# A change to a kernel

A Trainium2 kernel in Tile. Each change is traced through the code before it is run; then its result is given, and at the end why.

## The inputs

From the reference program:

~~~python
D_MODEL = 1024
BATCH = 1
SEQ = 2048
DEPTH = 1
CHUNK = 64
N_META = 16
D_MIX = D_MODEL
HEAD_DIM = 64
LRU_WIDTH = D_MIX // 4
LRU_HEADS = LRU_WIDTH // HEAD_DIM
CONV_A = 4
LRU_C = 8.0
FOX_WIDTH = D_MIX // 2
FOX_HEADS = FOX_WIDTH // HEAD_DIM
Q_BLOCK = 128
RWKV_WIDTH = D_MIX - LRU_WIDTH - FOX_WIDTH
RWKV_HEADS = RWKV_WIDTH // HEAD_DIM
W_RANK = 64
A_RANK = 64
G_RANK = 128
V_RANK = 32
GN_EPS = 64e-5
A_COLS = 2 * LRU_WIDTH
B_COLS = 3 * FOX_WIDTH + FOX_HEADS
C_COLS = 3 * RWKV_WIDTH + W_RANK + A_RANK + G_RANK
D_IN = A_COLS + B_COLS + C_COLS
C_SPLITS = (RWKV_WIDTH, 2 * RWKV_WIDTH, 3 * RWKV_WIDTH, 3 * RWKV_WIDTH + W_RANK, 3 * RWKV_WIDTH + W_RANK + A_RANK)
D_FF = 2816
CONV_F = 3
EPS = 1e-6
kernel_name = "hybrid_lru_fox_rwkv7_stream_block"
~~~

The reference program's inputs, by name, type and shape:

~~~text
x: float32 [1, 2048, 1024]
meta_tokens: float32 [16, 1024]
norm_mix_pre: float32 [1, 1024]
norm_mix_post: float32 [1, 1024]
norm_ffn_pre: float32 [1, 1024]
norm_ffn_post: float32 [1, 1024]
w_in: float32 [1, 1024, 3080]
w_out: float32 [1, 1024, 1024]
lru_conv_w: float32 [1, 4, 256]
lru_conv_b: float32 [1, 256]
lru_gate_a_w: float32 [1, 4, 64, 64]
lru_gate_a_b: float32 [1, 256]
lru_gate_x_w: float32 [1, 4, 64, 64]
lru_gate_x_b: float32 [1, 256]
lru_lambda: float32 [1, 256]
fox_f_bias: float32 [1, 8]
rwkv_mu: float32 [1, 1024]
rwkv_w0: float32 [1, 256]
rwkv_w_up: float32 [1, 64, 256]
rwkv_a0: float32 [1, 256]
rwkv_a_up: float32 [1, 64, 256]
rwkv_g_up: float32 [1, 128, 256]
rwkv_v0: float32 [0, 256]
rwkv_v_down: float32 [0, 256, 32]
rwkv_v_up: float32 [0, 32, 256]
rwkv_k_k: float32 [1, 256]
rwkv_k_a: float32 [1, 256]
rwkv_r_k: float32 [1, 4, 64]
rwkv_ln_w: float32 [1, 256]
rwkv_ln_b: float32 [1, 256]
ffn_up: float32 [1, 1024, 5632]
ffn_conv: float32 [1, 3, 5632]
ffn_down: float32 [1, 2816, 1024]
~~~

## The kernel

This version passes the check below. Parts that the changes do not touch are left out, as marked.

~~~python
from contextlib import ExitStack, nullcontext
import concourse.bass as bass
import concourse.tile as tile
from concourse import mybir
from concourse.masks import make_identity
from concourse._compat import with_exitstack
F32 = mybir.dt.float32
F32R = mybir.dt.float32r
BF16 = mybir.dt.bfloat16
I32 = mybir.dt.int32
AF = mybir.ActivationFunctionType
ALU = mybir.AluOpType
AX = mybir.AxisListType
PSUM = bass.MemoryType.PSUM
DRAM = bass.MemoryType.DRAM
P = 128
D = 1024
KD = D // P
META = 16
SEQ = 2048
T = SEQ + META
EPS = 1e-6
PAD = 64
A_ROWS = 512
C_ROWS = 1024
FF = 2816
NFF = FF // P
class Core:
    def __init__(self, tc, ctx):
# ... lines 30 to 34 left out
        self.const = ctx.enter_context(tc.tile_pool(name="const", bufs=1))
        self.ident = self.const.tile([P, P], F32, name="ident")
        make_identity(nc, self.ident[:])
        self.flip = 0
        self.root = self.apart = False
        self.turns = 0
    def n(self, s):
        self.uid += 1
        return f"{s}_{self.uid}"
    def evac(self, out, src):
        self.flip ^= 1
        if self.flip:
            self.acted = self.nc.scalar.activation(out, src, AF.Copy)
        else:
            self.nc.vector.tensor_copy(out, src)
# ... lines 50 to 55 left out
def rsqrt(nc, y, x, t):
    stt = nc.vector.scalar_tensor_tensor
    nc.vector.tensor_scalar(y.bitcast(I32), x.bitcast(I32), -0.5, RSQRT_SEED, op0=ALU.mult, op1=ALU.add)
    for _ in range(3):
# ... lines 60 to 62 left out
def rstd_from(nc, v, ss, width, apart=False):
# ... lines 64 to 68 left out
    for _ in range(3):
# ... lines 70 to 81 left out
    nc.vector.reciprocal(y, y)
    return y
def rstd_of(core, v, src, width, junk):
    ss = v[:, 4:5]
    if core.root:
        half = width // 2
        sums = ss, v[:, 5:6]
        for i, acc in enumerate(sums):
            cs = slice(half * i, half * i + half)
            core.nc.scalar.activation(junk[:, cs], src[:, cs], AF.Square, accum_out=acc)
# ... lines 92 to 107 stand in the diff
        ps = psum.tile([P, 4, P], F32, tag="mm", name=core.n("pst"))
        for k in range(4):
            nc.tensor.transpose(
                ps[:, k, :rows], xt[:rows, (k0 + k) * P : (k0 + k + 1) * P], core.ident[:rows, :rows]
            )
        ks = slice(k0, k0 + 4)
        for hi, lo, c, r0, n in pieces:
            ds_, ss_ = slice(c, c + n), slice(r0, r0 + n)
            nc.scalar.activation(hi[:, ks, ds_], ps[:, :, ss_], AF.Copy)
            nc.vector.tensor_tensor(lo[:, ks, ds_], ps[:, :, ss_], hi[:, ks, ds_], op=ALU.subtract)
def split_load(core, pool, raws, src, shape, tag):
    hi = pool.tile(shape, F32R, tag=tag + "h", name=core.n(tag + "h"))
    lo = pool.tile(shape, F32R, tag=tag + "l", name=core.n(tag + "l"))
    load_parts(core, raws, src, hi[:], lo[:])
    return hi, lo
def load_parts(core, raws, src, hi, lo):
    pool, tag, bufs = raws
    raw = pool.tile(list(hi.shape), F32, tag=tag, name=core.n("raw"), bufs=bufs)
    core.loaded = core.nc.sync.dma_start(raw[:], src)
    core.rounded = core.nc.scalar.activation(hi, raw[:], AF.Copy)
    core.nc.vector.tensor_tensor(lo, raw[:], hi, op=ALU.subtract)
def mm3(nc, out, ah, al, bh, bl, first, last, more=False):
    nc.tensor.matmul(out, ah, bh, start=first, stop=False, skip_group_check=more)
    nc.tensor.matmul(out, ah, bl, start=False, stop=False, skip_group_check=more)
    nc.tensor.matmul(out, al, bh, start=False, stop=last, skip_group_check=more)
def w_in_tokens(part):
# ... lines 134 to 140 stand in the diff
        n = sum(r for _, r in tl)
# ... lines 142 to 153 stand in the diff
def w_in_weights(core, pools, w_in, c0, scr, part):
    if part == 0:
        src = w_in[:, c0 : c0 + P].rearrange("(k p) c -> p k c", p=P)
        pair = split_load(core, pools["w"], (pools["nt"], "nt_x", None), src, [P, KD, P], "w")
    else:
        core.turns += part == 2
        pl, tags = (pools["nt"], ("nt_x", "nt_x")) if core.turns % 4 > 1 else (pools["w"], ("wh", "wl"))
        pair = [pl.tile([P, KD, P], F32R, tag=tag, name=core.n(s)) for s, tag in zip(("wh", "wl"), tags)]
    for t, kept in zip(pair, w_in_kept(scr, c0)):
        t = t[:].rearrange("p k c -> p (k c)").bitcast(F32)
        core.loaded = core.nc.sync.dma_start(*((kept, t) if part == 0 else (t, kept)))
    return pair
def w_in_step(core, pools, psum, weights, block, kind, c0, scr):
    nc = core.nc
    wh, wl = weights
    st = pools["st"]
    t0, n, tl, hi, lo = block
    ps = psum.tile([P, 512], F32, tag="mm", name=core.n("psp"))
    for k in range(KD):
        mm3(nc, ps[:, :n], wh[:, k], wl[:, k], hi[:, k], lo[:, k], k == 0, k == KD - 1)
    if kind in ("q", "k"):
        sc = 0.125 if kind == "q" else 1.0
        r0 = c0 - (512 if kind == "q" else 1024)
        oh = st.tile([P, 400], F32R, tag="sth", name=core.n("sth"))
        ol = st.tile([P, 400], F32R, tag="stl", name=core.n("stl"))
        core.acted = nc.scalar.activation(oh[:, :n], ps[:, :n], AF.Copy, scale=sc)
        nc.vector.scalar_tensor_tensor(ol[:, :n], ps[:, :n], sc, oh[:, :n], op0=ALU.mult, op1=ALU.subtract)
        nc.sync.dma_start(scr[kind + "h"][r0 : r0 + P, t0 : t0 + n], oh[:, :n].bitcast(F32))
        nc.sync.dma_start(scr[kind + "l"][r0 : r0 + P, t0 : t0 + n], ol[:, :n].bitcast(F32))
        return
    o = st.tile([P, 400], F32, tag="sth", name=core.n("stp"))
    core.evac(o[:, :n], ps[:, :n])
    if kind != "v":
        r0 = c0 if kind == "a" else c0 - 2056 + A_ROWS
        nc.sync.dma_start(scr["p"][r0 : r0 + P, PAD + t0 : PAD + t0 + n], o[:, :n])
        return
    def turn():
        r0 = c0 - 1536
        pt = psum.tile([P, 4, P], F32, tag="mm", name=core.n("psv"))
        for i, (s, rows) in enumerate(tl):
            nc.tensor.transpose(pt[:rows, i], o[:, s - t0 : s - t0 + rows], core.ident[:])
        ot = st.tile([P, 4, P], F32, tag="stv", name=core.n("stv"))
        i0 = 0
        if tl[0][1] < P:
            s, rows = tl[0]
            core.evac(ot[:rows, 0], pt[:rows, 0])
            nc.sync.dma_start(scr["v"][s : s + rows, r0 : r0 + P], ot[:rows, 0])
            i0 = 1
        m = len(tl)
        core.evac(ot[:, i0:m], pt[:, i0:m])
        s = tl[i0][0]
        nc.sync.dma_start(
            scr["v"][s : s + P * (m - i0), r0 : r0 + P].rearrange("(j p) c -> p j c", p=P), ot[:, i0:m]
        )
    return turn
def w_in_gate(core, pools, psum, w_in, blocks, scr, part):
    nc = core.nc
    c0 = 2048
    w = pools["w"].tile([P, KD, P], F32R, tag="wh", name=core.n("fw"))
    flat, kept = w[:].rearrange("p k c -> p (k c)").bitcast(F32), w_in_kept(scr, 3 * D)[0]
    if part == 0:
        raw = pools["st"].tile([P, KD, 8], F32, tag="stv", name=core.n("fraw"))
        nc.sync.dma_start(raw[:], w_in[:, c0 : c0 + 8].rearrange("(k p) c -> p k c", p=P))
        nc.vector.memset(w[:].bitcast(F32), 0.0)
        nc.scalar.activation(w[:, :, 0:8], raw[:], AF.Copy)
        nc.vector.tensor_tensor(w[:, :, 32:40], raw[:], w[:, :, 0:8], op=ALU.subtract)
        nc.sync.dma_start(kept, flat)
    else:
        nc.sync.dma_start(flat, kept)
    for t0, n, tl, hi, lo in blocks:
        ps = psum.tile([P, 512], F32, tag="mm", name=core.n("psf"))
        for k in range(KD):
            nc.tensor.matmul(ps[:, :n], w[:, k], hi[:, k], start=k == 0, stop=False)
            nc.tensor.matmul(ps[:, :n], w[:, k], lo[:, k], start=False, stop=k == KD - 1)
        a = pools["st"].tile([8, 400], F32, tag="sth", name=core.n("fa"))
        nc.scalar.activation(a[:, :n], ps[32:40, :n], AF.Copy)
# ... lines 230 to 239 stand in the diff
    def step(*args):
        after = w_in_step(core, pools, psum, *args, scr)
# ... lines 242 to 248 stand in the diff
            yield block is blocks[-1]
    last = [(w_in_weights(core, pools, w_in, c0, scr, part), kind, c0) for kind, c0 in units[-2:]]
    for block in blocks:
        for w, kind, c0 in last:
            step(w, block, kind, c0)
            yield kind == "q" and c0 == last[-1][2]
def scratch(tc, ctx, core):
    dr = ctx.enter_context(tc.tile_pool(name="scr", bufs=1, space=DRAM))
    scr = {
        "p": dr.tile([A_ROWS + C_ROWS, PAD + T], F32, name="scr_p"),
        "v": dr.tile([T, 512], F32, name="scr_v"),
        "f": dr.tile([8, T], F32, name="scr_f"),
        "ch": dr.tile([8, T], F32, name="scr_ch"),
        "cl": dr.tile([8, T], F32, name="scr_cl"),
        "den": dr.tile([8, T], F32, name="scr_den"),
        "rden": dr.tile([8, T], F32, name="scr_rden"),
        "mix": dr.tile([D, T], F32, name="scr_mix"),
        "h": dr.tile([T, D], F32, name="scr_h"),
        "ff": dr.tile([FF, SEQ], F32, name="scr_ff"),
# ... lines 268 to 273 stand in the diff
    for s in ("qh", "ql", "kh", "kl"):
        scr[s] = dr.tile([512, T], F32, name="scr_" + s)
    return scr
NH = 8
NKT = 17
NEG = -1e30
KHALF = META + 8 * P
MAX_CUTS = [0, 400, 912, 1424, 1936, 2064]
def attn_consts(core):
    nc = core.nc
    c = core.const
    core.future = c.tile([META, META], F32, name="future")
    core.futureb, core.identb = (c.tile([P, P], BF16, name=s) for s in ("futureb", "identb"))
# ... lines 287 to 291 left out
    nc.vector.tensor_copy(core.identb[:], core.ident[:])
    core.ones_row = c.tile([1, P], F32, name="ones_row")
    nc.vector.memset(core.ones_row[:], 1.0)
    core.ccol = c.tile([P, NKT, NH], F32, name="ccol")
    nc.vector.memset(core.ccol[:], 0.0)
    core.cref = c.tile([P, NKT, NH], F32, name="cref")
    core.ncref = c.tile([1, NKT, NH], F32, name="ncref")
    core.ctail = c.tile([NH, META], F32, name="ctail")
    nc.vector.memset(core.ctail[:], 0.0)
    core.ones_col = c.tile([P, 1], F32R, name="ones_col")
    nc.vector.memset(core.ones_col[:].bitcast(F32), 1.0)
    core.ones_64 = c.tile([META, 64], F32, name="ones_64")
    nc.vector.memset(core.ones_64[:], 1.0)
    core.ones_8 = c.tile([NH, 1], F32, name="ones_8")
    nc.vector.memset(core.ones_8[:], 1.0)
def gate_block(core, R, f_bias, scr, tl):
    nc = core.nc
    t0, n = tl[0][0], sum(r for _, r in tl)
    if t0 == 0:
        core.fb = core.const.tile([NH, 1], F32, name="fb")
# ... lines 312 to 321 left out
    nc.vector.tensor_tensor(x, x, a, op=ALU.subtract)
# ... lines 323 to 332 left out
    nc.scalar.activation(ch, c, AF.Copy, scale=-1.0)
    nc.vector.scalar_tensor_tensor(cl, c, -1.0, ch, op0=ALU.mult, op1=ALU.subtract)
# ... lines 335 to 337 left out
    ps = R.pe()
    for i in range(full):
        nc.tensor.transpose(ps[:, NH * i : NH * i + NH], call[:, P * i : P * i + P], core.ident[:NH, :NH])
    js = slice(j0, j0 + full)
    nc.vector.tensor_copy(core.ccol[:, js].rearrange("p j h -> p (j h)"), ps[:, : NH * full])
    if t0 + n == T:
        ps = R.pe()
        nc.tensor.transpose(ps[:META, :NH], call[:, P * full :], core.ident[:NH, :NH])
        nc.vector.tensor_copy(core.ccol[:META, NKT - 1], ps[:META, :NH])
        js = slice(j0, j0 + full + 1)
    ps = R.pe()
# ... lines 349 to 353 left out
    nc.scalar.activation(core.ncref[:, js].rearrange("p j h -> p (j h)"), ps[0:1, :w], AF.Copy, scale=-1.0)
class Attn:
    ONES = 1
    def __init__(self, core, pool, psum, more, scr):
        self.core, self.pool, self.psum, self.more, self.scr = core, pool, psum, more, scr
# ... lines 359 to 364 left out
        for i in range(self.AHEAD + 1):
# ... lines 366 to 381 left out
    def fixed(self, q, k, ones):
        if q is not None:
# ... lines 384 to 386 left out
        if k is not None:
            self.nc.gpsimd.memset(k[64:128].bitcast(F32), 0.0)
            self.nc.gpsimd.memset(k[64 : 64 + ones].bitcast(F32), 1.0)
    def next(self, s):
        self.turn[s] = (self.turn[s] + 1) % len(self.ring[s])
        return self.ring[s][self.turn[s]]
    def t(self, shape, tag, dt=F32, bufs=2):
        return self.pool.tile(shape, dt, tag=tag, name=self.core.n(tag), bufs=bufs)
    def ps(self, tag, bufs):
        return self.psum.tile([P, 512], F32, tag=tag, name=self.core.n(tag), bufs=bufs)
# ... lines 397 to 401 left out
    def keys(self, h, nt):
        nc, scr = self.nc, self.scr
        n = META + P * (nt - 1)
        r = slice(64 * h, 64 * h + 64)
# ... lines 406 to 410 left out
        else:
            (k1, v1), k2 = self.next("k"), self.next("k2")
# ... lines 413 to 427 left out
        nc, core, scr = self.nc, self.core, self.scr
        k1, k2, v1 = keys
        r = slice(64 * h, 64 * h + 64)
        t0, n, ref = META + 512 * b, 512, 4 * b
# ... lines 432 to 443 left out
        for i, (qo, rows, prior) in enumerate(qt):
# ... lines 445 to 460 left out
        ps = self.mx()
# ... lines 462 to 475 left out
    def meta(self, pool):
        nc, core, scr = self.nc, self.core, self.scr
# ... lines 478 to 485 left out
        for t, r0, src in ((k2, 0, "kh"), (q3, 0, "qh"), (k1, 0, "kh"), (k1, 64, "kl"), (q1, 0, "qh"), (q1, 64, "qh"), (q2, 0, "ql")):
# ... lines 487 to 493 left out
        ps = eight(self.mx(), META)
# ... lines 495 to 507 left out
        ps = self.mx()
# ... lines 509 to 511 left out
        ps = eight(self.mx(), META)
# ... lines 513 to 534 left out
    def pieces(b):
        ends = [META + P * (4 * b + i + 1) for i in range(4)]
        return sum(sum(a < e for a in MAX_CUTS[:-1]) for e in ends)
    def weights(self, h, b, keys, queries, fill):
        nc, core, scr = self.nc, self.core, self.scr
        k1, k2, v1 = keys
        q1, q2, bias = queries
        t0, n = META + 512 * b, 512
# ... lines 543 to 549 left out
        def group_scores(group):
            nonlocal done
            out = []
            for jj in range(0, len(group), 2):
# ... lines 554 to 557 left out
                for j, rows, c0, mw, mo in group[jj : jj + 2]:
                    w, ks = n - c0, P * j
# ... lines 560 to 573 left out
        def group_values(group, ps_, start, end):
# ... lines 575 to 578 left out
            for i, ((p, _), (j, rows, c0, mw, mo)) in enumerate(zip(ps_, group)):
                at = 64 * (i % 2)
                with core.tc.issue_after(self.scored.ins):
                    mm = nc.tensor.matmul(
# ... lines 583 to 669 left out
    AHEAD = 2
# ... lines 671 to 690 left out
        for i, step in enumerate(ready):
# ... lines 692 to 695 left out
        for _ in self.beside:
# ... lines 697 to 699 left out
def columns(core, pool, psum, vecs, name, out=None):
# ... lines 701 to 704 left out
    at = 0
    rows = pool.tile([P, P], F32, tag="colrows", name=core.n("rows"))
# ... lines 707 to 730 left out
def rwkv_consts(core, pool, psum, w):
# ... lines 732 to 762 left out
    ps = psum.tile([P, 512], F32, tag="ae", bufs=1, name=core.n("psspr"))
# ... lines 764 to 795 left out
    k["st"] = c.tile([P, 5, 2, 64], F32, name="rstate")
# ... lines 797 to 803 left out
class Rwkv:
# ... lines 805 to 810 left out
        self.core, self.pool, self.dpool, self.psum, self.epsum = core, pool, dpool, psum, epsum
        self.scr, self.k = scr, k
# ... lines 813 to 816 left out
    def ps(self):
        return self.psum.tile([P, 512], F32, tag="at", name=self.core.n("rps"), bufs=2)
    def pe(self):
        return self.epsum.tile([P, 512], F32, tag="ae", name=self.core.n("eps"), bufs=1)
    def raw(self, row, c0, c1):
        raw = self.t([P, 2, 260], "raw", bufs=2)[:, :, : c1 - c0]
        self.nc.sync.dma_start(raw, self.scr["p"][row : row + 2 * P, c0:c1].rearrange("(p r) t -> r p t", p=2))
        return raw
    def mixed(self, row, col, c0, n, outs):
        nc, k = self.nc, self.k
        raw = self.raw(C0R + row, c0 - 1, c0 + n)
# ... lines 828 to 832 left out
    def block(self, b):
# ... lines 834 to 836 left out
        c0 = PAD + self.start(b)
# ... lines 838 to 854 left out
        for rows, s, out in ((slice(0, 64), "w0_h", sig), (slice(64, 128), "a0_h", av)):
# ... lines 856 to 865 left out
        ps = self.pe()
# ... lines 867 to 884 left out
        ps = both(self.pe())
# ... lines 886 to 905 left out
        ps = self.pe()[:, : 2 * n]
# ... lines 907 to 910 left out
    def chunks(self, b, nch, sg, rav, bk, wc, bon):
        nc, k, core = self.nc, self.k, self.core
# ... lines 913 to 918 left out
        for c0 in range(0, m2, 4):
# ... lines 920 to 977 left out
        xt, xr, u1, x1 = (xu[0:64, i] for i in range(4))
# ... lines 979 to 1046 left out
        gt, rp = self.t([P, m2, CH], "gt"), rav[:, :, 0]
# ... lines 1048 to 1060 left out
        st = k["st"]
        nc.vector.tensor_copy(st[:, 0], st[:, 4])
        gain = self.ps().rearrange("p (c a t) -> p c a t", a=2, t=64)
# ... lines 1064 to 1087 left out
        on = og[:R_, 0:4].rearrange("p j t -> p (j t)")[:, : 256 * ntl].rearrange("p (q a t) -> p q a t", a=2, t=P)
        fo = og[:, 8:12].rearrange("p j t -> p (j t)")[:, : 2 * CH * nch].rearrange("p (a t) -> p a t", a=2)
        sm = self.t([P, 4, ntl * 2, 2], "gsm")
        mean, ss, r1, t0 = (sm[:R_, i] for i in range(4))
# ... lines 1092 to 1141 left out
        t0 = self.start(b) + a
# ... lines 1143 to 1186 left out
def lru_block(core, R, scr, k, b):
    nc = core.nc
    t0 = max(0, Rwkv.start(b))
    n = min(T, Rwkv.start(b + 1)) - t0
    c0 = PAD + t0
    tt = nc.vector.tensor_tensor
    stt = nc.vector.scalar_tensor_tensor
    def tl(s):
        return R.t([P, 256], s, bufs=2 if s == "lu" else 1)[:, :n]
    def raw(row, a):
# ... lines 1197 to 1206 left out
        ps = R.pe()
# ... lines 1208 to 1236 left out
class Banks:
    def __init__(self, core, pools):
        self.core, self.pools, self.wide, self.turn = core, pools, False, -1
    def next(self):
        if not self.wide:
            pool, tag, n = self.pools[-2]
        else:
            self.turn += 1
            ring = [p for p in self.pools for _ in range(p[2])]
            pool, tag, n = ring[self.turn % len(ring)]
        return pool.tile([P, 512], F32, tag=tag, name=self.core.n("pswo"), bufs=n)
def w_out_split(core, pool, w_out, scr):
    for k in range(KD):
        raw = pool.tile([P, D], F32, tag="nt_x", name=core.n("raw"))
# ... lines 1251 to 1253 left out
        hi, lo = (pool.tile([P, D], F32R, tag="nt_x", name=core.n("wo")) for _ in range(2))
# ... lines 1255 to 1261 left out
def w_out_load(core, pool, scr):
    nc = core.nc
    wh = pool.tile([P, KD, D], F32R, tag="woh", name="woh", bufs=1)
    wl = pool.tile([P, KD, D], F32R, tag="wol", name="wol", bufs=1)
# ... lines 1266 to 1269 left out
def w_out_tile(core, pool, psum, scr, w, x, meta, gain, s, rows, v, after=()):
    nc = core.nc
    wh, wl = w
# ... lines 1273 to 1276 left out
        for ins in after:
            order.enter_context(core.tc.issue_after(ins.ins))
        load_parts(core, (pool, "wr", 1), mixed, mh[:, :, :rows], ml[:, :, :rows])
    xt = pool.tile([P, D], F32, tag="wx", name=core.n("wx"))
# ... lines 1281 to 1283 left out
        ps = psum.next()
# ... lines 1285 to 1288 left out
    junk = pool.tile([P, D], BF16, tag="jk", name=core.n("jk"), bufs=1)
# ... lines 1290 to 1307 left out
        core.finished = nc.vector.tensor_tensor(x[:rows, cs], x[:rows, cs], y, op=ALU.add)
# ... lines 1309 to 1313 left out
        nc.scalar.activation(junk, y, AF.Square, accum_out=acc)
# ... lines 1315 to 1325 left out
HK = KD // 2
SUPERS = 3
# ... lines 1328 to 1332 left out
def ffn_fetch(core, pool, scr, s, rows):
    xt = pool.tile([P, D], F32, tag="nt_x", name=core.n("xt"))
    t0 = s + META - HALO
    core.nc.sync.dma_start(xt[:rows], scr["h"][t0 : t0 + rows, :])
    return xt
def ffn_norm(core, psum, xt, s, rows, rs, gain, quarters, sup, after=nullcontext):
# ... lines 1339 to 1341 left out
    for half in range(2):
        ps = psum.tile([P, 4, P], F32, tag="mm", name=core.n("pst"))
        for k in range(HK):
            k0 = P * (HK * half + k)
# ... lines 1346 to 1360 left out
def ffn_sums(core, q, after=nullcontext):
# ... lines 1362 to 1367 left out
def split(core, hi, lo, src, eng=None):
    core.nc.scalar.activation(hi, src, AF.Copy)
    (eng or core.nc.vector).tensor_tensor(lo, src, hi, op=ALU.subtract)
def ffn_operand(core, pools, q, i):
    core.slot = (getattr(core, "slot", -1) + 1) % len(pools)
# ... lines 1373 to 1407 left out
class UpWeights:
    def __init__(self, core, raws, ring, w_up, scr, j, sup):
        self.core, self.raws, self.ring, self.w_up, self.scr, self.j = core, raws, ring, w_up, scr, j
        self.own = sup == 0 and j not in EARLY
        self.raw = {s: self.load(s) for s in ("g0", "v0", "v1", "g1")} if self.own else {}
    def new(self):
        return self.raws.tile([P, HK, P], F32, tag="uq", name=self.core.n("uq"))
    def load(self, s):
        raw, j = self.new(), self.j
        if s in SUMS:
            src = self.kept(s)
        else:
            r0, c0 = 512 * int(s[1]), FF * (s[0] == "v") + P * j
            src = self.w_up[r0 : r0 + 512, c0 : c0 + P].rearrange("(k p) c -> p k c", p=P)
# ... lines 1422 to 1426 left out
    def operand(self, i):
        core, s = self.core, OPERANDS[i][0]
        if not self.own:
            raw = self.load(s)
        elif s in SUMS:
            x, y, op = SUM_OF[s]
            raw = self.raw[s] = self.raw["v0"] if s == "s3" else self.new()
            core.nc.gpsimd.tensor_tensor(raw[:], self.raw[x][:], self.raw[y][:], op=op)
            core.nc.sync.dma_start(self.kept(s), raw[:])
        else:
            raw = self.raw[s]
# ... lines 1438 to 1454 left out
def ffn_up(core, raws, ring, pool, banks, w_up, cw, scr, between, tokens):
# ... lines 1456 to 1458 left out
    units = [(sup, j) for sup in range(SUPERS) for j in range(NFF)]
    ahead = UpWeights(core, raws, ring, w_up, scr, 0, 0)
    ws, xs, own = [], [], ahead
# ... lines 1462 to 1468 left out
        core.taken = nc.scalar.activation(y[:, :n], src[:, 2 : n + 2], AF.Copy, scale=cw[:, 88 + cc : 89 + cc])
# ... lines 1470 to 1477 left out
        core.pooled = nc.gpsimd.tensor_tensor(v[:, :n], g[:, :n], v[:, :n], op=ALU.mult)
        nc.sync.dma_start(scr["ff"][P * j : P * j + P, b0 : b0 + n], v[:, :n])
    for at, (sup, j) in enumerate(units):
# ... lines 1481 to 1485 left out
        if more:
            ahead = UpWeights(core, raws, ring, w_up, scr, *units[at + 1][::-1])
        ws_next, bank = [], {}
        turn ^= 1
        for i, (name, (_, _, at_)) in enumerate(PRODUCTS.items()):
            w, x = ws[i], xs[i]
            first = at_ not in bank
# ... lines 1493 to 1527 left out
            else:
                src = ps
                if not more:
                    src = s("ga")
                    nc.scalar.activation(src, ps, AF.Copy)
                va = conv(src, 1, j, n[0])
                ending(ga, va, j, b0[0], n[0])
        ws = ws_next
DOWN_PRODUCTS = {
# ... lines 1537 to 1544 left out
def down_operands(core, raw, slot, w_down, scr, k, some=range(len(DOWN_PRODUCTS))):
    out, of = [], list(DOWN_PRODUCTS.values())
    for i in some:
        s, t = of[i][1], raw()
        if s in DOWN_SUMS:
            a = 512 * DOWN_SUMS.index(s)
            src = scr["ds"][k, :, a : a + 512]
        else:
            r0, c0 = P * (2 * k + int(s[1])), 512 * (s[0] == "r")
            src = w_down[r0 : r0 + P, c0 : c0 + 512]
        core.nc.sync.dma_start(t, src)
# ... lines 1556 to 1559 left out
class Down:
    def __init__(self, core, spool, fpool, rpool, epool, psum, scr, gain, out):
        self.core, self.spool, self.fpool, self.rpool, self.epool, self.psum = core, spool, fpool, rpool, epool, psum
        self.scr, self.gain, self.out = scr, gain, out
    def side(self, k, pair):
        core, nc = self.core, self.core.nc
        u = self.fpool.tile([P, 8, P], F32, tag="u", name=core.n("u"))
        src = self.scr["ff"][2 * P * k : 2 * P * (k + 1), 2 * P * pair : 2 * P * (pair + 1)]
        self.loaded = nc.sync.dma_start(
            u[:, 0:4].rearrange("p (j i) t -> p j (i t)", j=2), src.rearrange("(j p) t -> p j t", p=P)
        )
        if k == DOWN_PAIRS:
            fo = self.fpool.tile([P, 2, 4, P], F32R, tag="fo", name=core.n("fo"))
            split(core, fo[:, 0], fo[:, 1], u[:, 0:4])
            return {s: (fo[:, 0, i], fo[:, 1, i]) for i, s in enumerate(("b0", "a0", "b1", "a1"))}
# ... lines 1575 to 1577 left out
        tt(s2, s1, a0, op=ALU.subtract)
        tt(s3, a0, b0, op=ALU.subtract)
        tt(s4, a1, s2, op=ALU.subtract)
        fo = self.fpool.tile([P, 2, 7, P], F32R, tag="fo", name=core.n("fo"))
        split(core, fo[:, 0], fo[:, 1], u[:, 1:8])
        return {s: (fo[:, 0, i], fo[:, 1, i]) for i, s in enumerate(DOWN_SIDE)}
    def bank(self):
        return self.psum.tile([P, 512], F32, tag="dn", name=self.core.n("psd"))
    def pair(self, pair, ks, weights, ahead, rest=None, stored=False, following=None):
        core, nc = self.core, self.core.nc
        tt = nc.vector.tensor_tensor
        ps = {s: self.bank() for s in DOWN_PRODUCTS}
        if rest:
            ps["rb"] = self.bank()
        def products(k, side, some):
            for (name, (s, _)), wk in list(zip(DOWN_PRODUCTS.items(), weights(k)))[some]:
                last = k == ks[-1] and not (rest and name in ("p2", "p3", "p4"))
                mm3(nc, ps[name][:], *side[s], wk[:, 0], wk[:, 1], k == ks[0], last, stored)
        kept = []
        for i, k in enumerate(ks):
            side = self.side(k, pair)
            weights(k)
            ahead(i)
            products(k, side, slice(0, 4))
            kept.append((k, side, slice(4, None)))
            while kept and not (rest and following is None and k == ks[-2]):
                products(*kept.pop(0))
            if stored and i == DOWN_STORED:
                for name, half in zip(("p4", "rb", "p2", "p3"), self.parts):
                    if name == "rb":
                        nc.scalar.activation(ps[name][:], half[:], AF.Copy)
                    else:
                        tt(ps[name][:], ps[name][:], half[:], op=ALU.add)
            if following is not None and k == ks[-DOWN_FETCH]:
                with core.tc.issue_after(self.loaded.ins):
                    self.parts = self.fetch(following)
        if rest:
            side = self.side(DOWN_PAIRS, pair)
            for name, s, c in (("p4", "b", 0), ("rb", "b", 512), ("p2", "a", 0), ("p3", "a", 512)):
                for i in range(2):
                    wh, wl = (rest[i][:, j, c : c + 512] for j in range(2))
                    mm3(nc, ps[name][:], *side[f"{s}{i}"], wh, wl, not stored and name == "rb" and i == 0, i == 1, stored)
# ... lines 1620 to 1623 left out
        nc.scalar.activation(la, ps["p1"][:], AF.Copy)
        nc.scalar.activation(rb, ps["p5"][:], AF.Copy)
        nc.scalar.activation(lb, ps["p7"][:], AF.Copy)
# ... lines 1627 to 1635 left out
    def fetch(self, pair):
        out = []
        for i, c in ((0, 0), (0, 512), (1, 0), (1, 512)):
            t0 = P * (2 * pair + i)
            t = self.rpool.tile([P, 512], F32, tag="dq", name=self.core.n("pt"))
            self.core.nc.sync.dma_start(t[:], self.scr["part"][t0 : t0 + P, c : c + 512])
            out.append(t)
        return out
    def rows(self, pair):
        out = []
        for i in range(2):
            t0 = META + P * (2 * pair + i)
            t = self.spool.tile([P, D], F32, tag="hx", name=self.core.n("hx"))
# ... lines 1649 to 1651 left out
    def first(self, pair, ks, weights, ahead):
        nc = self.core.nc
        for i, halves in zip((1, 0), self.pair(pair, ks, weights, ahead)):
            t0 = P * (2 * pair + i)
            for c, y in enumerate(halves):
                nc.sync.dma_start(self.scr["part"][t0 : t0 + P, 512 * c : 512 * c + 512], y)
    def second(self, pair, ks, weights, ahead, rest, stored, following):
        core, nc = self.core, self.core.nc
        a, b, junk = self.pair(pair, ks, weights, ahead, rest, stored, following)
        with core.tc.issue_after(self.loaded.ins):
            hx = self.rows(pair)
        for i, halves in ((0, b), (1, a)):
            t0 = P * (2 * pair + i)
            for c, done in enumerate(add_scaled(core, self.spool, halves, self.gain, hx[i], junk)):
                if following is None:
                    nc.sync.dma_start(self.out[t0 : t0 + P, 512 * c : 512 * c + 512], done)
# ... lines 1668 to 1673 stand in the diff
HELD = 7, 8
class Beside:
    def __init__(self, pace):
        self.pace, self.due, self.gens = pace, 0.0, []
    def add(self, gen):
        self.gens.append(gen)
    def step(self):
        while self.gens:
            try:
                next(self.gens[0])
                return True
            except StopIteration:
                self.gens.pop(0)
        return False
    def advance(self):
        self.due += self.pace if self.gens else 0.0
        while self.due >= 1.0:
            self.due -= 1.0
            if not self.step():
                break
    def finish(self):
        while self.step():
            pass
def recurrences(core, R, lk, f_bias, scr, blocks, part):
    for blk in blocks:
        gate_block(core, R, f_bias, scr, blk[2])
        yield
    for b in ((0, 1, 2), (3, 4, 5), (6, 7, 8))[part]:
        gen = R.block(b)
        while next(gen) != R.SOLVED:
            yield
        yield from R.ending
        R.ending = gen
        yield from lru_block(core, R, scr, lk, b)
_INS = [
    "x", "meta_tokens", "norm_mix_pre", "norm_mix_post", "norm_ffn_pre", "norm_ffn_post", "w_in", "w_out",
# ... lines 1710 to 1713 left out
_OUTS = [((1, SEQ, D), "float32")]
@with_exitstack
def hybrid_block_kernel(ctx: ExitStack, tc: tile.TileContext, args, out):
    a = {s: v[0] if s != "meta_tokens" else v for s, v in args.items()}
    nc = tc.nc
    core = Core(tc, ctx)
    scr = scratch(tc, ctx, core)
    x, meta = a["x"], a["meta_tokens"]
    out = out[0]
    base = core.const
    def run(gen):
        for _ in gen:
            pass
    def pool(es, name, bufs, **kw):
        return es.enter_context(tc.tile_pool(name=name, bufs=bufs, **kw))
    right = {"side": "right"}
    early = {"reuse_waits": "tile"}
    def spread(pl, vec, name):
        t = pl.tile([P, D], F32, tag=name, name=name)
        nc.sync.dma_start(t[:], vec.rearrange("(o n) -> o n", o=1).broadcast_to([P, D]))
# ... lines 1734 to 1736 left out
    with ExitStack() as p1:
        core.const = pool(p1, "const1", 1)
        dp = pool(p1, "dp", 2, space=DRAM)
        rec = ExitStack()
        ps_rw = pool(rec, "ps_rw", 2, space=PSUM, **right)
        ps_ae = pool(rec, "ps_ae", 1, space=PSUM, **right)
        gp = pool(rec, "gp", 1, **right)
        rp = pool(rec, "rp", 1, **right)
        with ExitStack() as p1a:
            ps_mm = pool(p1a, "ps_mm", 5, space=PSUM)
            g_pre = spread(pool(p1a, "gpre", 1), a["norm_mix_pre"], "g_pre")
# ... lines 1748 to 1765 stand in the diff
                        core, gp, ps_ae,
                        {
                            s[5:]: (v.rearrange("h d -> (h d)") if s == "rwkv_r_k" else v)
                            for s, v in a.items() if s.startswith("rwkv_")
                        },
                    )
                    lk = lru_consts(
                        core, gp, ps_ae,
                        {
# ... lines 1775 to 1779 left out
                    columns(core, gp, ps_ae, [a["ffn_conv"].rearrange("i (r p) -> (i r) p", p=P)], "", cw)
                    R = Rwkv(core, rp, dp, ps_rw, ps_ae, scr, rk)
                    beside = Beside(PACE)
                i = READY + 1 if part == 0 else 1
                for whole in units:
                    if whole and i == READY + 1:
                        beside.add(recurrences(core, R, lk, a["fox_f_bias"], scr, blocks, part))
                    beside.advance()
                    if not whole:
# ... lines 1789 to 1801 stand in the diff
        rec.close()
        p2 = ExitStack()
        ps_wo = [pool(p2, "ps_wo", 2, space=PSUM, **right)]
        with ExitStack() as p1b:
            more = pool(p1b, "ps_more", 1, space=PSUM, **right, **early)
            at = Attn(core, pool(p1b, "ap", 2, **early), pool(p1b, "ps_at", 1, space=PSUM), more, scr)
            pool(p1b, "pad", 1, **right).tile([P, 23872], F32, name="pad")
            at.run(pool(p1b, "mt", 1, **right, **early), pool(p1b, "k2", 1, **right, **early))
    qp = pool(ctx, "qp", 1, **early)
    gf = pool(ctx, "gf", 1, **early)
    with ExitStack() as p3:
# ... lines 1813 to 1819 left out
        tiles = [
            [(i, f, r) for i, (f, r) in enumerate(FFN_TILES) if f < FBLK * 2 * s + FBLK + FN and f + r > FBLK * 2 * s]
            for s in range(SUPERS)
        ]
        rs = {}
        with p2:
# ... lines 1826 to 1833 left out
            for i, (f, rows) in enumerate(FFN_TILES):
                with tc.issue_after(at.steps[-2].ins) if i in HELD else nullcontext():
                    rs[i] = w_out_tile(
                        core, wp, banks, scr, w, x, meta, g_post, f + META - HALO, rows,
# ... lines 1838 to 1842 left out
                if i == LATE:
                    with tc.issue_after(core.finished.ins):
                        at.later.pop()[2]()
                for _ in range(NORMS if i > LATE else 0):
                    if todo:
                        q, f, rows = todo.pop(0)
                        xt = ffn_fetch(core, np_, scr, f, rows)
                        ffn_norm(core, ps_n, xt, f, rows, rs[q], g_fpre, quarters[0], 0)
# ... lines 1851 to 1865 left out
        def between(sup, j):
            for _ in range(1 + (j % 4 == 3) if sup else 0):
                next(later, None)
# ... lines 1869 to 1877 left out
            elif sup == SUPERS:
                if j in DOWN_FROM:
                    raw = lambda: tmp.tile([P, 512], F32, tag="uq", name=core.n("raw"))[:]
                    k = DOWN_FROM.index(j)
                    some = range(min(len(DOWN_PRODUCTS), len(down) - len(DOWN_PRODUCTS) * k))
                    ws[k] = down_operands(core, raw, slot, a["ffn_down"], scr, k, some)
            elif fetched:
                q, f, rows, xt = fetched.pop(0)
                fetch()
                behind = lambda: tc.issue_after(core.conved.ins)
                if rs[q] is None:
                    junk = ps_n.tile([P, 512], F32, tag="mm", name=core.n("psj"))
                    v = rsv[:rows, 6 * q : 6 * q + 6]
                    sums_ = v[:, 4:5], v[:, 5:6]
                    for half, acc in enumerate(sums_):
                        with tc.issue_after(core.taken.ins):
                            nc.scalar.activation(
                                junk[:rows], xt[:rows, 512 * half : 512 * half + 512], AF.Square, accum_out=acc
                            )
                    with behind():
                        rs[q] = rstd_root(core, v, sums_, D)
                ffn_norm(core, ps_n, xt, f, rows, rs[q], g_fpre, quarters[sup], sup, behind)
                if not fetched:
                    sums.append(ffn_sums(core, quarters[sup], lambda: tc.issue_after(core.pooled.ins)))
            else:
                for _ in range(2):
                    next(sums[-1], None)
        later = down_sums(core, tmp, a["ffn_down"], scr, lambda: tc.issue_after(core.pooled.ins))
# ... lines 1906 to 1909 left out
    with ExitStack() as p4:
# ... lines 1911 to 1914 left out
        g_fpost = dpe.tile([P, D], F32, tag="gain", name="g_fpost")
        dpo = pool(p4, "dpo", 2, **early)
        dws = [pool(p4, f"dw{i}", n, **early) for i, n in enumerate(DOWN_SLOTS[:2])]
        dpe = [dpe] * 2 + [pool(p4, "dpe1", 1, **early)] * 3
        dwn = pool(p4, "dwn", 1, **early)
        dws += [pool(p4, f"dw{i + 2}", n, **early) for i, n in enumerate(DOWN_SLOTS[2:])]
        down[:0] = [dws[i] for i, n in DOWN_TURNS for _ in range(n)]
        steps = Down(core, dpo, dpf, dwr, dpe, ps_d, scr, g_fpost, out)
        pairs = SEQ // (2 * P)
        ended = core.taken.ins, core.conved.ins
        def weights(k):
            have = ws.setdefault(k, [])
            if len(have) < len(DOWN_PRODUCTS):
                raw = lambda: dwr.tile([P, 512], F32, tag="dq", name=core.n("raw"))[:]
                with ExitStack() as behind:
                    for ins in ended if k in range(*DOWN_HELD) else ():
                        behind.enter_context(tc.issue_after(ins))
                    some = range(len(have), len(DOWN_PRODUCTS))
                    have += down_operands(core, raw, slot, a["ffn_down"], scr, k, some)
            return have
        rest = []
        for i in range(2):
            rest.append(dwn.tile([P, 2, D], F32R, tag=f"r{i}", name=core.n("dwn")))
        for pair in range(pairs - 1):
            def ahead(i):
                if pair == DOWN_REST and i == DOWN_AHEAD:
                    for i, t in enumerate(rest):
                        at = P * (2 * DOWN_PAIRS + i)
                        with tc.issue_after(steps.loaded.ins):
                            load_parts(core, (dpo, "hx", None), a["ffn_down"][at : at + P, :], t[:, 0], t[:, 1])
            steps.first(pair, range(DOWN_CUT), weights, ahead)
            if pair == 1:
                gain = a["norm_ffn_post"].rearrange("(o n) -> o n", o=1).broadcast_to([P, D])
                nc.sync.dma_start(g_fpost[:], gain)
        def ahead(i):
# ... lines 1950 to 1954 left out
        for pair in range(pairs - 1):
            following = pair + 1 if pair < pairs - 2 else None
            steps.second(pair, range(DOWN_CUT, DOWN_PAIRS), weights, lambda i: None, rest, True, following)
def kernel(**inputs):
# ... lines 1959 to 1965 left out
    for name in _INS:
        a = _np.ascontiguousarray(inputs[name])
        arrays[f"in_{name}_dram"] = a
        args[name] = nc.dram_tensor(
# ... lines 1970 to 1977 left out
~~~

## The check

Each version is built for the chip and then run in the instruction-level simulator with its race detector on. The run must end, and the outputs must be finite and agree with the reference within bounds. A version can fail by a data race, a semaphore race, a deadlock, NaN or inf, wrong values, a read of memory that it has not written, or a refusal by the build. The simulator fills memory that was never written with NaN and refuses most reads of bytes that still belong to an earlier tile. Tile gives a tile its slot at its first write; tiles of one tag take their slots in the order in which the code first writes them, while other ready work may be reordered; a deadlock over slots is found when the kernel is built.

## Change 1, to the kernel above

~~~diff
--- before.py
+++ after.py
@@ -92,16 +92,17 @@
         return rstd_root(core, v, sums, width)
     core.nc.scalar.activation(junk, src, AF.Square, accum_out=ss)
     return rstd_from(core.nc, v, ss, width, core.apart)
-def norm_transpose(core, pools, psum, src, rows, gain, pieces, after=nullcontext):
+def normed(core, pools, src, rows, gain):
     nc = core.nc
     xt = pools["nt"].tile([P, D], F32, tag="nt_x", name=core.n("xt"))
     nc.sync.dma_start(xt[:rows], src)
     junk = pools["st"].tile([P, D], BF16, tag="stv", name=core.n("xj"))
     v = pools["nt"].tile([P, 6], F32, tag="rs", name=core.n("rs"))
-    with after():
-        rs = rstd_of(core, v[:rows], xt[:rows], D, junk[:rows])
+    rs = rstd_of(core, v[:rows], xt[:rows], D, junk[:rows])
     nc.vector.scalar_tensor_tensor(xt[:rows], xt[:rows], rs, gain[:rows], op0=ALU.mult, op1=ALU.mult)
-    transpose_split(core, psum, xt, rows, pieces)
+    return xt
+def norm_transpose(core, pools, psum, src, rows, gain, pieces):
+    transpose_split(core, psum, normed(core, pools, src, rows, gain), rows, pieces)
 def transpose_split(core, psum, xt, rows, pieces):
     nc = core.nc
     for k0 in range(0, KD, 4):
@@ -134,7 +135,7 @@
     tiles = [(0, META)] + [(META + P * i, P) for i in range(SEQ // P)]
     cuts = ((0, 4, 7), (7, 10, 13), (13, 15, 17))[part]
     return [tiles[a:e] for a, e in zip(cuts, cuts[1:])]
-def w_in_norm(core, pools, psum, x, meta, gain, part):
+def w_in_blocks(core, pools, part):
     blocks = []
     for b, tl in enumerate(w_in_tokens(part)):
         t0 = tl[0][0]
@@ -142,22 +143,49 @@
         hi = pools["xn"].tile([P, KD, n], F32R, tag=f"xh{b}", name=core.n("xh"))
         lo = pools["xn"].tile([P, KD, n], F32R, tag=f"xl{b}", name=core.n("xl"))
         blocks.append((t0, n, tl, hi, lo))
+    return blocks
+def w_in_norm(core, pools, psum, x, meta, gain):
+    blocks = w_in_blocks(core, pools, 0)
     for t0, n, tl, hi, lo in blocks:
         for s, rows in tl:
             src = meta if s < META else x[s - META : s - META + rows, :]
-            late = part == 1 and (s, rows) not in blocks[0][2][:2]
-            after = (lambda: core.tc.issue_after(core.rounded.ins)) if late else nullcontext
-            norm_transpose(core, pools, psum, src, rows, gain, [(hi, lo, s - t0, 0, rows)], after)
+            norm_transpose(core, pools, psum, src, rows, gain, [(hi, lo, s - t0, 0, rows)])
+    return blocks
+def w_in_ahead(core, pools, psum, x, gain, scr, part):
+    nc = core.nc
+    for b, tl in enumerate(w_in_tokens(part)):
+        for s, rows in tl:
+            xt = normed(core, pools, x[s - META : s - META + rows, :], rows, gain)
+            for k0 in range(0, KD, 4):
+                ps = psum.tile([P, 4, P], F32, tag="mm", name=core.n("pst"))
+                for k in range(4):
+                    nc.tensor.transpose(ps[:, k], xt[:, (k0 + k) * P : (k0 + k + 1) * P], core.ident[:])
+                o = pools["st"].tile([P, 4, P], F32, tag="stv", name=core.n("xs"))
+                core.evac(o[:], ps[:])
+                c = s - tl[0][0]
+                nc.sync.dma_start(scr["xt"][part - 1, b, :, k0 : k0 + 4, c : c + P], o[:])
+            yield
+def w_in_fetch(core, pools, scr, part):
+    nc = core.nc
+    blocks = w_in_blocks(core, pools, part)
+    for b, (t0, n, tl, hi, lo) in enumerate(blocks):
+        for k0 in range(0, KD, 2):
+            ks = slice(k0, k0 + 2)
+            raw = lo[:, ks].bitcast(F32)
+            nc.sync.dma_start(raw, scr["xt"][part - 1, b, :, ks, :n])
+            nc.scalar.activation(hi[:, ks], raw, AF.Copy)
+            nc.vector.tensor_tensor(lo[:, ks], raw, hi[:, ks], op=ALU.subtract)
     return blocks
 def w_in_kept(scr, c0):
     return scr["wk"][c0 // P]
-def w_in_weights(core, pools, w_in, c0, scr, part):
+def w_in_weights(core, pools, w_in, c0, scr, part, first=False):
     if part == 0:
         src = w_in[:, c0 : c0 + P].rearrange("(k p) c -> p k c", p=P)
         pair = split_load(core, pools["w"], (pools["nt"], "nt_x", None), src, [P, KD, P], "w")
     else:
-        core.turns += part == 2
-        pl, tags = (pools["nt"], ("nt_x", "nt_x")) if core.turns % 4 > 1 else (pools["w"], ("wh", "wl"))
+        core.turns += part == 2 and not first
+        other = first or core.turns % 4 > 1
+        pl, tags = (pools["nt"], ("nt_x", "nt_x")) if other else (pools["w"], ("wh", "wl"))
         pair = [pl.tile([P, KD, P], F32R, tag=tag, name=core.n(s)) for s, tag in zip(("wh", "wl"), tags)]
     for t, kept in zip(pair, w_in_kept(scr, c0)):
         t = t[:].rearrange("p k c -> p (k c)").bitcast(F32)
@@ -209,7 +237,8 @@
 def w_in_gate(core, pools, psum, w_in, blocks, scr, part):
     nc = core.nc
     c0 = 2048
-    w = pools["w"].tile([P, KD, P], F32R, tag="wh", name=core.n("fw"))
+    pl, tag = (pools["nt"], "nt_x") if part else (pools["w"], "wh")
+    w = pl.tile([P, KD, P], F32R, tag=tag, name=core.n("fw"))
     flat, kept = w[:].rearrange("p k c -> p (k c)").bitcast(F32), w_in_kept(scr, 3 * D)[0]
     if part == 0:
         raw = pools["st"].tile([P, KD, 8], F32, tag="stv", name=core.n("fraw"))
@@ -230,10 +259,9 @@
         o = pools["st"].tile([8, 400], F32, tag="stl", name=core.n("fo"))
         nc.vector.tensor_tensor(o[:, :n], ps[0:8, :n], a[:, :n], op=ALU.add)
         nc.sync.dma_start(scr["f"][:, t0 : t0 + n], o[:, :n])
-    yield False
-    yield True
+        yield
 def w_in_part(core, pools, psum, w_in, blocks, scr, part):
-    yield from w_in_gate(core, pools, psum, w_in, blocks, scr, part)
+    gate = w_in_gate(core, pools, psum, w_in, blocks, scr, part)
     units = [("c", 2056 + P * i) for i in range(8)] + [("a", P * i) for i in range(4)]
     units += [(s, c + P * i) for s, c in (("k", 1024), ("v", 1536), ("q", 512)) for i in range(4)]
     waiting = [None]
@@ -242,7 +270,19 @@
         if waiting[0]:
             waiting[0]()
         waiting[0] = after
-    for kind, c0 in units[:-2]:
+    first = 2 if part else 0
+    some = [
+        (w_in_weights(core, pools, w_in, c0, scr, part, i == 0), kind, c0) for i, (kind, c0) in enumerate(units[:first])
+    ]
+    for block in blocks:
+        next(gate)
+        yield part == 0 and block is blocks[-1]
+        for w, kind, c0 in some:
+            step(w, block, kind, c0)
+            yield block is blocks[-1]
+    if part:
+        yield True
+    for kind, c0 in units[first:-2]:
         w = w_in_weights(core, pools, w_in, c0, scr, part)
         for block in blocks:
             step(w, block, kind, c0)
@@ -268,6 +308,7 @@
         "part": dr.tile([SEQ, D], F32, name="scr_part"),
         "us": dr.tile([NFF, P, 4 * 512], F32, name="scr_us"),
         "wo": dr.tile([KD, 2, P, D], F32, name="scr_wo"),
+        "xt": dr.tile([2, 2, P, KD, 384], F32, name="scr_xt"),
         "wk": dr.tile([3 * D // P + 1, 2, P, D], F32, name="scr_wk"),
         "ds": dr.tile([DOWN_PAIRS, P, 4 * 512], F32, name="scr_ds"),
     }
@@ -1668,6 +1709,7 @@
             if following is not None:
                 nc.sync.dma_start(self.out[t0 : t0 + P, :], hx[i][:])
 READY = 13
+AHEAD = range(1, 13, 2), range(4, 18, 4)
 PACE = 1.25
 WIDE = (0, 5)
 LATE, NORMS = 8, 2
@@ -1748,18 +1790,20 @@
             pools = {"xn": pool(p1a, "xn", 1), "nt": pool(p1a, "nt", 4), "w": pool(p1a, "w", 2), "st": pool(p1a, "st", 2)}
             sums = up_sums(core, pool(p1a, "us", 1), a["ffn_up"], scr, EARLY)
             split_out = w_out_split(core, pools["nt"], a["w_out"], scr)
-            following = w_in_norm(core, pools, ps_mm, x, meta, g_pre, 0)
+            ahead = [w_in_ahead(core, pools, ps_mm, x, g_pre, scr, part) for part in (1, 2)]
             for part in range(3):
-                blocks = following
+                blocks = w_in_fetch(core, pools, scr, part) if part else w_in_norm(core, pools, ps_mm, x, meta, g_pre)
                 if part == 0:
                     zeros = pools["st"].tile([P, PAD], F32, tag="sth", name="zeros")
                     nc.vector.memset(zeros[:], 0.0)
                     for r in range(0, A_ROWS + C_ROWS, P):
                         nc.gpsimd.dma_start(scr["p"][r : r + P, 0:PAD], zeros[:])
                 units = w_in_part(core, pools, ps_mm, a["w_in"], blocks, scr, part)
-                for _ in range(READY if part == 0 else 0):
+                for i in range(READY if part == 0 else 0):
                     while not next(units):
                         pass
+                    if i in AHEAD[0]:
+                        next(ahead[0])
                 if part == 0:
                     attn_consts(core)
                     rk = rwkv_consts(
@@ -1789,13 +1833,13 @@
                         continue
                     if part == 1 and i > 1:
                         next(split_out, None)
+                    if part == 1 and i in AHEAD[1]:
+                        next(ahead[1])
                     if part and i % 2 == 0:
                         with tc.issue_after(core.loaded.ins):
                             next(sums, None)
                     i += 1
                 run(sums) if part == 2 else None
-                if part < 2:
-                    following = w_in_norm(core, pools, ps_mm, x, meta, g_pre, part + 1)
         beside.finish()
         for _ in R.ending:
             pass
~~~

### Trace

**1. Hunks in diff order.**
- `normed` is split out of `norm_transpose`. The `after` context is gone; tags `nt_x`, `stv`, `rs` stay.
- `w_in_norm` now serves part 0 only. `w_in_blocks` makes the `xh`/`xl` tiles. `w_in_ahead` norms, transposes and stores to `scr["xt"]`. `w_in_fetch` loads it back and splits it into hi and lo.
- `w_in_weights` gets `first`, which puts that pair into `nt_x`; `core.turns` skips it.
- `w_in_gate` takes `nt_x` for parts 1 and 2 and yields once per block.
- `w_in_part` interleaves the gate with the first two units when `part` is nonzero.
- `scr["xt"]` is new, `[2, 2, P, KD, 384]`.
- `AHEAD` is a new module name, and the driver steps the `ahead` generators.

**2. Is every `scr["xt"]` byte written before it is read?** Part 1 cuts are (7,10,13), two blocks of 3 tiles, so 6 tiles and n = 384. `range(1,13,2)` gives 1,3,5,7,9,11, six `next(ahead[0])` calls inside `range(READY)` = 0..12. Each call runs one tile through its stores up to `yield`, and k0 = 0, 4 cover all eight k. Column offsets c are 0, 128, 256. Part 2 cuts (13,15,17) give 4 tiles, n = 256, offsets 0 and 128. `range(4,18,4)` gives 4,8,12,16, four calls, provided `i` reaches 16 in part 1. The fetch reads only `:n`, so columns 256..383 of part 2 are never read.

**3. Does `i` reach 16 in part 1?** `i` starts at 1 and grows on a whole unit. Block 0 yields False three times. Block 1 yields False for the gate, then True, True. `if part: yield True` adds a third. Units[2:-2] are 20 more, assuming the unshown yield in that loop is the one the diff prints, `yield block is blocks[-1]`. The last pair yields True once per block through `kind == "q" and c0 == last[-1][2]`, two more. The total is 25, so 4, 8, 12 and 16 are all met. `ahead[1]` is finished in trace order before `w_in_fetch(..., 2)`.

**4. Does the recurrence still start after its producers?** In part 0, `first` is 0 and `some` is empty; the gate yields False then True, one whole. Twelve c and a units make 13, which is `READY`. In part 1 the 13 wholes are 2 + 1 + 10: both early units, the extra True, then ten units, again all 12 units and the gate. The extra `yield True` therefore keeps the count. At `i == READY + 1` = 14, `beside.add` receives blocks whose `scr["f"]` was stored by both gate steps. The gate generator is advanced twice and has two blocks, so no StopIteration arises.

**5. Layout of the stored transpose.** `nc.tensor.transpose(ps[:, k], xt[:, (k0 + k) * P : ...])` puts feature within chunk on partitions and tokens on columns. It is stored at `[part - 1, b, :, k0 : k0 + 4, c : c + P]` and read as `[:, ks, :n]` into `lo[:, ks]`, shape [P, 2, n]. This agrees with the `[P, KD, n]` operand. All ahead tiles have 128 rows, so the full `core.ident[:]` fits and no partial rows stay unwritten. The PSUM tile is 4 × 128 × 4 = 2048 bytes, one bank.

**6. Is the in-place split safe?** `raw = lo[:, ks].bitcast(F32)` is filled by DMA. ScalarE reads it for `hi[:, ks]`, then VectorE computes `lo[:, ks] = raw - hi`. VectorE's write must follow ScalarE's read; it also reads `hi`, which that same ScalarE instruction wrote, so the data dependency orders it. The overlap within the VectorE instruction is exact, address for address. The Trainium skill's VectorE page warns about partially overlapping operands in 2-port modes and says `tensor_tensor` has no such mode; here each element is read before its own result is written. Both inputs start at partition 0, so the different-quadrant hang does not apply. The F32 view of an F32R tile as DMA target also occurs in `w_in_weights`, and the final writer of `lo` outputs F32R.

**7. Reuse of `xh0`, `xl0`, `xh1`, `xl1` with one slot each.** Part 1's fetch first writes `lo` after every part 0 matmul reading it has been traced, since `units` is exhausted before the next `part`. Their release needs only those matmuls, and none waits on part 1. The fetch's DRAM reads follow the ahead stores, which also precede them. No cycle forms.

**8. `nt_x`, four slots: can the held tiles exceed them?** In part 1 the order is wh, wl (`first`), then fw: three held until block 1. Between these first writes and their last readers the driver sees False yields until `i` = 1, where `i > 1` bars `split_out` and 1 is not in `AHEAD[1]`. At `i` = 2, `split_out` enters, and by then the second early unit's block 1 step has been traced, as have the last uses of all three. `w_out_split` takes raw, hi, lo, three tiles per k; one ahead `xt` beside them makes four. Its yield lines are left out, but even a generator stopped with all three live leaves one slot.

**9. Part 2 placement.** For the first unit `core.turns` stays 0. The second unit gets 1 and uses `w`. Units[2:22] get 2..21; turns 2, 3 use `nt`, 4, 5 use `w`. The last two get 22 and 23, with 22 % 4 = 2 and 23 % 4 = 3, so both pairs sit in `nt_x`: exactly four tiles held through the last loop. Does anything else take `nt_x` there? `split_out` and `ahead[1]` are guarded by `part == 1`, and no weights are loaded in that loop. `up_sums` is given its own `us` pool. Turns 20, 21 are in `w`, and 18, 19's `nt_x` tiles are released by matmuls already traced. Four fits four.

**10. Part 0 with the extra `xt`.** Weight raws in `nt_x` are consumed at once by the split. `xt` is released by its PE transposes. `stv` gets junk (2048 bytes BF16) and `xs` (2048 bytes) over two slots; neither is held across a yield. The deferred v `turn` allocates its own `stv` when called. `mm` banks are evacuated immediately by `core.evac`, ordered by dependencies.

**11. Names and removed ordering.** `Attn` reads `self.AHEAD`, so the module `AHEAD` does not shadow its 2. The list `ahead` is consumed before the local `def ahead(i)` rebinds it. The removed `issue_after(core.rounded.ins)` was a scheduling edge on its engine; data dependencies remain. `core.loaded` is still set before `issue_after(core.loaded.ins)`. SBUF slot sizes do not grow, since [P, KD, P] F32 is 4 KiB as before. `scr["xt"]` is about 6.3 MB of DRAM.

**12. Weighing.** No fault followed from the steps. The riskiest new access is the full four-slot `nt_x` use at the end of part 2, closed by the `part == 1` guards on the other users. Next is the in-place `lo`, ordered through `hi`. The left-out yields of `w_out_split` leave a small doubt. The forecast is that the version will pass.

Verdict before the run: it passes the check (chance of passing: 89 in 100).

### Result

The version passed the check. It also gave the right result on a Trainium2 chip.

## Why change 1 passed

A near version deadlocked:

~~~text
DeadlockException: Deadlock detected!
Tile fw_448_3314 (needed by I-3315, InstDMACopy from kernel.py::249) is waiting for a slot of tag 'wh' of pool 'w' (bufs=2); all of that tag's slots are held by wh_444_3306, wh_446_3310.
Tile wl_512_3810 (needed by I-3812, InstDMACopy from kernel.py::191) is waiting for a slot of tag 'wl' of pool 'w' (bufs=2); all of that tag's slots are held by wl_445_3307, wl_447_3311.
Tile rwxf_888_6528 (needed by I-6529, InstMemset from kernel.py::1025) is waiting for a slot of tag 'rw_xf' of pool 'rp' (bufs=1); all of that tag's slots are held by rwxf_738_5393.
[cut]
~~~

From that version to this one:

~~~diff
--- before.py
+++ after.py
@@ -179,11 +179,12 @@
 def w_in_kept(scr, c0):
     return scr["wk"][c0 // P]
-def w_in_weights(core, pools, w_in, c0, scr, part):
+def w_in_weights(core, pools, w_in, c0, scr, part, first=False):
     if part == 0:
         src = w_in[:, c0 : c0 + P].rearrange("(k p) c -> p k c", p=P)
         pair = split_load(core, pools["w"], (pools["nt"], "nt_x", None), src, [P, KD, P], "w")
     else:
-        core.turns += part == 2
-        pl, tags = (pools["nt"], ("nt_x", "nt_x")) if core.turns % 4 > 1 else (pools["w"], ("wh", "wl"))
+        core.turns += part == 2 and not first
+        other = first or core.turns % 4 > 1
+        pl, tags = (pools["nt"], ("nt_x", "nt_x")) if other else (pools["w"], ("wh", "wl"))
         pair = [pl.tile([P, KD, P], F32R, tag=tag, name=core.n(s)) for s, tag in zip(("wh", "wl"), tags)]
     for t, kept in zip(pair, w_in_kept(scr, c0)):
@@ -237,5 +238,6 @@
     nc = core.nc
     c0 = 2048
-    w = pools["w"].tile([P, KD, P], F32R, tag="wh", name=core.n("fw"))
+    pl, tag = (pools["nt"], "nt_x") if part else (pools["w"], "wh")
+    w = pl.tile([P, KD, P], F32R, tag=tag, name=core.n("fw"))
     flat, kept = w[:].rearrange("p k c -> p (k c)").bitcast(F32), w_in_kept(scr, 3 * D)[0]
     if part == 0:
@@ -270,5 +272,7 @@
         waiting[0] = after
     first = 2 if part else 0
-    some = [(w_in_weights(core, pools, w_in, c0, scr, part), kind, c0) for kind, c0 in units[:first]]
+    some = [
+        (w_in_weights(core, pools, w_in, c0, scr, part, i == 0), kind, c0) for i, (kind, c0) in enumerate(units[:first])
+    ]
     for block in blocks:
         next(gate)
~~~

In the near version the tightest place is the start of part 1. `some` loads two weight pairs before `next(gate)`, and both pairs, like the gate's `w`, are needed until block 1. In the near version all three "wh" tiles of part 1 went to pool 'w'; in part 2 `core.turns` would reach 2 at the second pair and send it to `nt_x`. The message says so: `fw_448_3314` waits for a 'wh' slot with `bufs=2`, held by `wh_444_3306` and `wh_446_3310`. Those two are released only after the block 1 steps, whose PSUM tiles of tag `mm` the code first writes behind that of block 0's gate matmuls, so they take their slots after it, and those gate matmuls need `fw`. The `wl_512_3810` and `rwxf_888_6528` lines are likely consequences.

Here `first` and `pl, tag = (pools["nt"], "nt_x") if part` put the first pair and the gate weight into `nt_x`: three of its four slots. Pool 'w' then holds one pair of its two. Other `nt_x` users start later: `split_out` needs `i > 1`, and `AHEAD[1]` starts at 4. By the code's counts either move alone would bring 'wh' down to two; not run. The rule, that a tile waits at its first write for a free slot of its tag, comes from the stated Tile behaviour and the message.

The trace in hindsight. Step 8 decided it: three `nt_x` tiles held until block 1, with `split_out` and `ahead[1]` kept out until the second early unit's last step is traced. Recounting agrees, as does step 9's 22 and 23 for the last two turns, which fills all four slots. Step 8 did not count 'wh' in pool `w`, the tag that ran out in the near version; it now holds one tile there. One remark is false: step 3 calls the yield of the `units[2:-2]` loop unshown, but the kernel prints `yield block is blocks[-1]` right after the lines that stand in the diff, so its count of 25 needs no assumption. Step 12 kept a small doubt over the left-out yields of `w_out_split`; the pass settles that doubt.

To carry over. When weight loads are hoisted ahead of an interleaved loop, count per tag every tile whose last reader lies in the final block, the gate's included, against `bufs` before its first write.
